# A change to a kernel

A Trainium2 kernel in Tile. Each change is traced through the code before it is run; then its result is given, and at the end why.

## The inputs

From the reference program:

~~~python
D_MODEL = 1024
BATCH = 1
SEQ = 1024
DEPTH = 1
N_META = 16
BLOCK = 128
PAD = BLOCK - N_META
WINDOW = 128
A_HEADS = 8
A_KV_HEADS = 2
A_HEAD_DIM = 64
B_HEADS = 8
B_HEAD_DIM = 64
B_Q_RANK = 256
B_KV_RANK = 128
IDX_HEADS = 4
IDX_DIM = 64
TOPK_MAX = 256
N_BUCKETS = 32
MAX_DISTANCE = 128
TOTAL_HEADS = A_HEADS + B_HEADS
D_FF = -(-8 * D_MODEL // (3 * 256)) * 256
EPS = 1e-6
NEG = -1e30
IN_WIDTHS = (A_HEADS * A_HEAD_DIM, A_KV_HEADS * A_HEAD_DIM, A_KV_HEADS * A_HEAD_DIM,
             B_Q_RANK, B_KV_RANK, IDX_HEADS * IDX_DIM, IDX_DIM, IDX_HEADS, 2 * D_MODEL)
IN_SPLITS = tuple(sum(IN_WIDTHS[:i + 1]) for i in range(len(IN_WIDTHS) - 1))
D_IN = sum(IN_WIDTHS)
kernel_name = "hybrid_gated_swa_sink_dsa_mla_block"
_drawn_inputs = setup_inputs
def setup_inputs(seed: int = 0) -> dict:
    key = jax.random.key(seed)
    ks = jax.random.split(key, 24)
    f32 = jnp.float32
    def dense(k, shape, fan_in):
        return jax.random.normal(k, shape, f32) * (fan_in ** -0.5)
    def gain(k, shape):
        return 1.0 + 0.05 * jax.random.normal(k, shape, f32)
    return {
        "x": jax.random.normal(ks[0], (BATCH, SEQ, D_MODEL), f32),
        "meta_tokens": jax.random.normal(ks[1], (N_META, D_MODEL), f32),
        "attn_norm_g": gain(ks[2], (DEPTH, D_MODEL)),
        "w_in": dense(ks[3], (DEPTH, D_MODEL, D_IN), D_MODEL),
        "b_gates": 0.02 * jax.random.normal(ks[4], (DEPTH, 2 * D_MODEL), f32),
        "q_norm_g": gain(ks[5], (DEPTH, B_Q_RANK)),
        "kv_norm_g": gain(ks[6], (DEPTH, B_KV_RANK)),
        "w_uq": dense(ks[7], (DEPTH, B_Q_RANK, B_HEADS * B_HEAD_DIM), B_Q_RANK),
        "w_uk": dense(ks[8], (DEPTH, B_KV_RANK, B_HEADS, B_HEAD_DIM), B_KV_RANK),
        "w_uv": dense(ks[9], (DEPTH, B_KV_RANK, B_HEADS, B_HEAD_DIM), B_KV_RANK),
        "idx_k_ln_g": gain(ks[10], (DEPTH, IDX_DIM)),
        "idx_k_ln_b": 0.02 * jax.random.normal(ks[11], (DEPTH, IDX_DIM), f32),
        "sinks": 0.5 * jax.random.normal(ks[12], (DEPTH, A_HEADS), f32),
        "rel_bias": 0.2 * jax.random.normal(ks[13], (N_BUCKETS, TOTAL_HEADS), f32),
        "w_branch_a": dense(ks[14], (DEPTH, A_HEADS * A_HEAD_DIM, D_MODEL), A_HEADS * A_HEAD_DIM),
        "w_branch_b": dense(ks[15], (DEPTH, B_HEADS * B_HEAD_DIM, D_MODEL), B_HEADS * B_HEAD_DIM),
        "w_out": dense(ks[16], (DEPTH, D_MODEL, D_MODEL), D_MODEL),
        "ffn_norm_g": gain(ks[17], (DEPTH, D_MODEL)),
        "w_ffn_gate": dense(ks[18], (DEPTH, D_MODEL, D_FF), D_MODEL),
        "w_ffn_up": dense(ks[19], (DEPTH, D_MODEL, D_FF), D_MODEL),
        "w_ffn_down": dense(ks[20], (DEPTH, D_FF, D_MODEL), D_FF),
        "final_norm_g": gain(ks[21], (D_MODEL,)),
    }
def setup_inputs(seed=0):
    import zlib
    import numpy as np
    out = dict(_drawn_inputs(seed))
    spreads = {}
    factors = {'attn_norm_g': 3.31,
     'b_gates': 8.0,
     'q_norm_g': 8.0,
     'kv_norm_g': 7.14,
     'idx_k_ln_g': 5.895,
     'idx_k_ln_b': 8.0,
     'sinks': 64.0,
     'rel_bias': 2.898,
     'ffn_norm_g': 6.502}
    for name, (base, spread) in spreads.items():
        noise = np.random.default_rng([zlib.crc32(name.encode()), seed]).standard_normal(out[name].shape)
        drawn = base * np.exp(spread * noise) if base else spread * noise
        out[name] = jnp.asarray(drawn.astype(out[name].dtype))
    for name, factor in factors.items():
        out[name] = (out[name] * factor).astype(out[name].dtype)
    return out
~~~

## The kernel

This version passes the check below. Parts that the changes do not touch are left out, as marked.

~~~python
from contextlib import ExitStack
import numpy as np
import concourse.bass as bass
from concourse import mybir
from concourse.masks import make_identity
F32 = mybir.dt.float32
F32R = mybir.dt.float32r
BF = mybir.dt.bfloat16
I32 = mybir.dt.int32
AF = mybir.ActivationFunctionType
ALU = mybir.AluOpType
AX = mybir.AxisListType
PSUM = bass.MemoryType.PSUM
DRAM = bass.MemoryType.DRAM
P = 128
D = 1024
KC = D // P
T = 1024
NB = T // P
NM = 16
C = NM + T
# ... lines 22 to 26 left out
EPS = 1e-6
NBUCK = 32
NT = 383
UNIT = 1024
# ... lines 31 to 33 left out
def width(j):
    return NM + P * (j + 1)
def pieces(n):
# ... lines 37 to 40 left out
        n -= step
    out.append(n)
    out = out[::-1]
    res, at = [], 0
    for s in out:
# ... lines 46 to 66 stand in the diff
        nc = self.nc
        if scale is None:
            nc.scalar.copy(hi, ps)
        else:
            nc.scalar.activation(hi, ps, AF.Copy, scale=scale)
        if lo_pool:
            nc.gpsimd.tensor_sub(lo, ps, hi.bitcast(F32))
        elif scale is None:
            nc.vector.tensor_sub(lo, ps, hi.bitcast(F32))
        else:
            nc.vector.scalar_tensor_tensor(lo, ps, scale, hi.bitcast(F32), op0=ALU.mult, op1=ALU.subtract)
    def spread(self, ps, hi, lo, scale):
        nc = self.nc
        hv = hi.rearrange("p (m e) q -> p m e q", e=2)
        lv = lo.rearrange("p (m e) q -> p m e q", e=2)
# ... lines 82 to 115 stand in the diff
            nc.gpsimd.tensor_sub(t[2], t[0], t[1].bitcast(F32))
            out += [(t[1][:, k, :], t[2][:, k, :]) for k in range(kn)]
        return out
    def mm3(self, ps, terms, start=True, stop=True):
        nc = self.nc
        n = len(terms)
        for i, (lh, ll, rh, rl) in enumerate(terms):
            nc.tensor.matmul(ps, lh, rh, start=start and i == 0, stop=False)
            nc.tensor.matmul(ps, lh, rl, start=False, stop=False)
            nc.tensor.matmul(ps, ll, rh, start=False, stop=stop and i == n - 1)
    def rsqrt(self, pool, v, n, tag):
        nc = self.nc
        y = pool.tile([P, n], F32, name=f"{tag}_y", tag=f"{tag}_y", bufs=1)
        a = pool.tile([P, n], F32, name=f"{tag}_a", tag=f"{tag}_a", bufs=1)
        yi = y.bitcast(I32)
        nc.vector.tensor_scalar(yi, v.bitcast(I32), 1, None, op0=ALU.logical_shift_right)
        nc.vector.tensor_scalar(yi, yi, -1.0, float(0x5F3759DF), op0=ALU.mult, op1=ALU.add)
        for _ in range(3):
            nc.vector.tensor_mul(a, y, y)
            nc.vector.scalar_tensor_tensor(a, a, -0.5, v, op0=ALU.mult, op1=ALU.mult)
            nc.vector.scalar_tensor_tensor(y, a, 1.5, y, op0=ALU.add, op1=ALU.mult)
        return y
    def run(self):
        self.phase1()
        self.phase_b()
        self.phase_mix()
        self.phase_ffn()
    def setup(self, tmp):
        nc, I, const = self.nc, self.I, self.const
# ... lines 145 to 151 left out
        self.zero = const.tile([P, 1], F32, name="zero")
        nc.vector.memset(self.zero, 0.0)
        raw = tmp.tile([rows, P], F32, name="vraw")
        at = 0
# ... lines 156 to 163 left out
        nc.scalar.dma_start(self.sink, I["sinks"].to_broadcast([P, 8]))
        pt = self.tp.tile([P, 512], F32, name="tp", tag="tp")
        nc.tensor.transpose(pt[:, :rows], raw, self.ident[:rows, :rows])
        nc.vector.tensor_copy(self.vec, pt[:, :rows])
        pt = self.tp.tile([P, 512], F32, name="tp", tag="tp")
# ... lines 169 to 171 left out
        nc.vector.tensor_scalar(self.vec[:, g:g + 16], self.vec[:, g:g + 16], 0.5, None, op0=ALU.mult)
        g = self.col["q_norm_g"]
        nc.vector.tensor_scalar(self.vec[:, g:g + 2], self.vec[:, g:g + 2], 0.125, None, op0=ALU.mult)
    def bias_tables(self, tmp):
        nc, I = self.nc, self.I
        self.bias_dram = [self.dr.tile([P, 8, NT], F32, name=f"bias_dram{k}") for k in range(2)]
        hot = tmp.tile([NBUCK, 2, NT], F32, name="hot")
# ... lines 179 to 196 stand in the diff
        self.nc.sync.dma_start(dst, skew)
    def phase1(self):
        nc, I = self.nc, self.I
        self.bqkv_dram = self.dr.tile([P, NB + 1, 384], F32, name="bqkv_dram")
        self.gate_dram = self.dr.tile([16, P, T], F32, name="gate_dram")
        self.oa_dram = self.dr.tile([P, 4, T], F32, name="oa_dram")
# ... lines 203 to 212 stand in the diff
            self.scores = [None] + [scp.tile([P, width(j)], F32, name=f"score{j}") for j in range(1, NB)]
# ... lines 214 to 232 stand in the diff
        self.xtiles = {}
        for b in (0, 1, 2, 3, NB, 4, 5, 6, 7):
            n = NM if b == NB else P
            t = self.xtiles[b] = xp.tile([n, D], F32, name=f"x{b}")
            nc.sync.dma_start(t, I["meta_tokens"] if b == NB else I["x"][0][P * b:P * b + P, :])
    def norm_x(self, xp):
        nc, I = self.nc, self.I
        gcol = self.col["attn_norm_g"]
        tiles = self.xtiles
        st = [xp.tile([P, 5], F32, name=f"ss{h}") for h in range(2)]
# ... lines 243 to 245 left out
        for half in range(2):
            blocks = list(range(4 * half, 4 * half + 4)) + ([NB] if half == 0 else [])
            ss = st[half]
# ... lines 249 to 256 left out
            for k in range(KC):
                pt = self.tp.tile([P, 512], F32, name="tp", tag="tp")
                for i in range(4):
                    nc.tensor.transpose(pt[:, P * i:P * i + P], tiles[4 * half + i][:, P * k:P * k + P], self.ident)
                cols = slice(NM + 512 * half, NM + 512 * half + 512)
                self.split(pt, self.xt_hi[:, k, cols], self.xt_lo[:, k, cols], scale=self.vec[:, gcol + k:gcol + k + 1])
            if half == 0:
                pt = self.tp.tile([P, 512], F32, name="tp", tag="tp")
                for k in range(KC):
                    nc.tensor.transpose(pt[:, NM * k:NM * k + NM], tiles[NB][:, P * k:P * k + P], self.ident[:NM, :NM])
                mv = xp.tile([P, KC, NM], F32, name="mv")
                nc.vector.tensor_mul(mv, pt[:, :P].rearrange("p (k t) -> p k t", k=KC),
                                     self.vec[:, gcol:gcol + KC].unsqueeze(2).to_broadcast([P, KC, NM]))
                self.split(mv, self.xt_hi[:, :, :NM], self.xt_lo[:, :, :NM])
    def tok(self, b):
        return slice(0, NM) if b == NB else slice(NM + P * b, NM + P * b + P)
    def x_terms(self, b, w, wcols):
        c = self.tok(b)
        return [(self.xt_hi[:, k, c], self.xt_lo[:, k, c], w[k][0][:, wcols], w[k][1][:, wcols]) for k in range(KC)]
    def win(self, lo, n):
# ... lines 277 to 283 stand in the diff
        iq = ip.tile([P, NB, 256], F32, name="iq")
        for b in [NB] + list(range(NB)):
            n = NM if b == NB else P
            ps = self.mm.tile([P, 512], F32, name="ps", tag="ps")
            lo = 68 if b == NB else 0
            self.mm3(ps[:n, lo:324], self.x_terms(b, w, slice(lo, 324)))
# ... lines 290 to 292 left out
            nc.vector.tensor_scalar(iw[:, b, :], ps[:, 320:324], 1.0 / 16, None, op0=ALU.mult)
            if b == 0:
                continue
            nc.scalar.copy(iq[:, b, :], ps[:, :256])
        NBP = NB + 1
        mu = ip.tile([P, NBP], F32, name="mu")
# ... lines 299 to 305 stand in the diff
        nc.vector.tensor_scalar(var, var, 1.0 / 64, EPS, op0=ALU.mult, op1=ALU.add)
        r = self.rsqrt(ip, var, NBP, "rk")
        ikd = ip.tile([P, NBP, 2, 64], F32, name="ikd")
# ... lines 309 to 315 stand in the diff
            for i, b in enumerate(bs):
                nc.tensor.transpose(pt[:, n * i:n * i + n], ikd[:n, b].rearrange("p o d -> p (o d)"), self.ident[:n, :n])
            c = slice(self.tok(bs[0]).start, self.tok(bs[-1]).stop)
            nc.vector.tensor_scalar(val[:, c], pt[:, :n * len(bs)], self.lnT[:, 0:1], self.lnT[:, 1:2], op0=ALU.mult, op1=ALU.add)
            nc.scalar.copy(ikT[:, c], val[:, c])
# ... lines 321 to 327 stand in the diff
                nc.tensor.transpose(pt[:, P * h:P * h + P], dup[:, h].rearrange("p o d -> p (o d)"), self.ident)
            iqt = [ip.tile([P, 4, P], F32R, name=nm, tag=nm, bufs=2) for nm in ("iqh", "iql")]
            self.split(pt.rearrange("p (h q) -> p h q", h=4), *iqt)
            for h in range(4):
                r = ip.tile([P, C], F32, name="relu", tag="relu", bufs=2)
                for at, n in pieces(W):
                    ps = self.sp.tile([P, 512], F32, name="s", tag="s")
                    nc.tensor.matmul(ps[:, :n], iqt[0][:, h, :], ikT[:, at:at + n], start=True, stop=False)
                    nc.tensor.matmul(ps[:, :n], iqt[1][:, h, :], ikT[:, at:at + n], start=False, stop=True)
                    nc.scalar.activation(r[:, at:at + n], ps[:, :n], AF.Relu)
                wcol = iw[:, j, h:h + 1]
                s = self.scores[j]
                if h == 0:
                    nc.vector.tensor_scalar(s, r[:, :W], wcol, None, op0=ALU.mult)
                else:
                    nc.vector.scalar_tensor_tensor(s, r[:, :W], wcol, s, op0=ALU.mult, op1=ALU.add)
            self.causal(self.scores[j][:, W - P:], P, 0, LOW)
    def causal(self, ap, n, off, fill):
        self.nc.gpsimd.affine_select(out=ap, in_=ap, pattern=[[-1, n]], compare_op=ALU.is_ge, fill=fill, base=off, channel_multiplier=1)
    def window_masks(self):
        b = self.bt_a
        g = self.nc.gpsimd
        g.affine_select(out=b, in_=b, pattern=[[0, 8], [-1, 256]], compare_op=ALU.is_ge, fill=NEG, base=P, channel_multiplier=1)
        g.affine_select(out=b, in_=b, pattern=[[0, 8], [1, 256]], compare_op=ALU.is_gt, fill=NEG, base=0, channel_multiplier=-1)
# ... lines 352 to 359 stand in the diff
        nc.vector.memset(ss, 1.0)
        for b in [NB] + list(range(NB)):
            n = NM if b == NB else P
            ps = self.mm.tile([P, 512], F32, name="ps", tag="ps")
            self.mm3(ps[:n, :256], self.x_terms(b, wa, slice(0, 256)))
            self.mm3(ps[:n, 256:], self.x_terms(b, wb, slice(0, 256)))
            src = ps[:n, :P].rearrange("p (h d) -> p h d", h=2)
            self.split(src, va[:n, b, :, 0, :], va[:n, b, :, 1, :])
            raw = ap.tile([P, 384], F32, name="bqkv", tag="pa", bufs=2)
            nc.scalar.activation(raw[:n, :256], ps[:n, P:384], AF.Square, accum_out=ss[:n, b, 0:1])
            nc.scalar.activation(raw[:n, 256:], ps[:n, 384:], AF.Square, accum_out=ss[:n, b, 1:2])
            sb = ss[:, b, :]
            nc.vector.tensor_scalar(sb[:, 0:1], sb[:, 0:1], 1.0 / 256, EPS, op0=ALU.mult, op1=ALU.add)
            nc.vector.tensor_scalar(sb[:, 1:2], sb[:, 1:2], 1.0 / 128, EPS, op0=ALU.mult, op1=ALU.add)
            r = self.rsqrt(ap, sb, 2, "rb")
            nc.vector.tensor_scalar(raw[:n, :256], ps[:n, P:384], r[:n, 0:1], None, op0=ALU.mult)
            nc.vector.tensor_scalar(raw[:n, 256:], ps[:n, 384:], r[:n, 1:2], None, op0=ALU.mult)
            nc.sync.dma_start(self.bqkv_dram[:n, b, :], raw[:n, :])
    def feature_cols(self, ps, w, wcols, lo, n):
        self.mm3(ps, [(w[k][0][:, wcols], w[k][1][:, wcols], self.xt_hi[:, k, lo:lo + n], self.xt_lo[:, k, lo:lo + n])
# ... lines 380 to 400 stand in the diff
                for m in range(2):
                    self.feature_cols(ps[:, m, :], wq, slice(P * m, P * m + P), NM + 256 * u, 256)
                self.spread(ps, qhi, qlo[0], 0.125)
                for b in range(2 * u, 2 * u + 2):
                    self.window_block(ap, g, b, (qhi, qlo[0]), ka[g])
    def window_block(self, ap, g, b, q, ka):
        nc = self.nc
        qc = slice(P * (b % 2), P * (b % 2) + P)
        W = 144 if b == 0 else 256
        k0 = NM + P * (b - 1) if b else 0
        pr = ap.tile([P, 4, 256], F32, name="pa", tag="pa", bufs=2)
        mx = ap.tile([P, 4], F32, name="mxa", tag="mxa", bufs=2)
        for hp in range(2):
            ps = self.sp.tile([P, 512], F32, name="s", tag="s")
# ... lines 415 to 422 stand in the diff
        es = ap.tile([P, 4], F32, name="esa", tag="esa", bufs=2)
        nm = ap.tile([P, 4], F32, name="nma", tag="nma", bufs=2)
        su = ap.tile([P, 4], F32, name="sua", tag="sua", bufs=2)
        nc.vector.tensor_scalar(nm, mx, -1.0, None, op0=ALU.mult)
        nc.vector.tensor_add(es, self.sink[:, 4 * g:4 * g + 4], nm)
        nc.scalar.activation(es, es, AF.Exp)
        for h in range(4):
            nc.scalar.activation(pr[:, h, :W], pr[:, h, :W], AF.Exp, bias=nm[:, h:h + 1], accum_out=su[:, h:h + 1])
        nc.vector.tensor_add(su, su, es)
        nc.vector.reciprocal(su, su)
        for h in range(4):
            nc.gpsimd.tensor_scalar(pr[:, h, :W], pr[:, h, :W], su[:, h:h + 1], 1.0, op0=ALU.mult, op1=ALU.mult)
        acc = self.pv.tile([P, 512], F32, name="pv", tag="pv")
        tiles = [(NB, 0, NM), (0, NM, P)] if b == 0 else [(b - 1, 0, P), (b, P, P)]
        for i, (blk, at, n) in enumerate(tiles):
            pt = self.tp.tile([P, 512], F32, name="tp", tag="tp")
# ... lines 439 to 451 left out
    def merge_heads(self, pool, acc, o):
        nc = self.nc
        _, nh, nq = acc.shape
# ... lines 455 to 460 left out
    def select_topk(self, ap):
# ... lines 462 to 476 left out
        def count(js, op, at=None):
            for j in js:
                junk = ap.tile([P, C], BF, name="cj", tag="cj", bufs=1)
                nc.vector.tensor_scalar(junk[:, :width(j)], self.scores[j], (thr if at is None else at)[:, j - 1:j], None,
                                        op0=op, op1=ALU.add, accum_out=cnt[:, j - 1:j])
        def signs(js):
            for j in js:
                junk = ap.tile([P, C], BF, name="sj", tag="sj", bufs=1)
                nc.scalar.activation(junk[:, :width(j)], self.scores[j], AF.Sign, bias=thr[:, j - 1:j], scale=-1.0,
                                     accum_out=cnt[:, j - 1:j])
# ... lines 487 to 500 left out
        def flush(ap_):
            a_ = aux[:, :ap_.shape[1]]
            nc.vector.scalar_tensor_tensor(a_, ap_, -1.0, ap_, op0=ALU.mult, op1=ALU.max)
            nc.vector.scalar_tensor_tensor(ap_, a_, 1.1754944e-38, ap_, op0=ALU.is_ge, op1=ALU.mult)
        flush(thr)
        up = ap.tile([P, n], F32, name="up")
        nc.vector.scalar_tensor_tensor(up, thr, -1.0, thr, op0=ALU.mult, op1=ALU.max)
        nc.vector.scalar_tensor_tensor(up, up, 1.2 * 2.0 ** -24, thr, op0=ALU.mult, op1=ALU.add)
# ... lines 509 to 513 left out
        nc.vector.scalar_tensor_tensor(ua, ca, float(TOPK), ua, op0=ALU.is_ge, op1=ALU.mult)
        nc.vector.tensor_add(ta, ta, ua)
        count(range(1, NB), ALU.is_gt)
        nc.vector.tensor_scalar(cnt, cnt, -1.0, float(TOPK), op0=ALU.mult, op1=ALU.add)
        for j in range(1, NB):
# ... lines 519 to 526 stand in the diff
            nc.vector.scalar_tensor_tensor(eq[:, :W], s, t, eq[:, :W], op0=ALU.is_gt, op1=ALU.add)
            nc.vector.tensor_scalar(self.mask[j], eq[:, :W], -1.0, -NEG, op0=ALU.add, op1=ALU.mult)
            self.causal(self.mask[j][:, W - P:], P, 0, NEG)
    def gates(self):
# ... lines 531 to 555 stand in the diff
        self.clear(self.vm.rearrange("p h d -> p (h d)"))
        self.kvp = self.b_es.enter_context(self.pool("kv"))
        self.kv0 = self.keys_values(self.kvp, 0)
# ... lines 559 to 568 stand in the diff
            qlo = [wp.tile([P, 4, 256], F32R, name=f"qlo{k}") for k in range(2)]
            for t in qlo:
                self.clear_lo(t)
            self.unit = 0
            for g in range(2):
                kb, vb = self.keys_values(self.kvp, 1) if g else self.kv0
                for sb in range(4):
                    self.sparse_block(wp, g, sb, kb, vb, pm, qlo[sb % 2])
        self.b_es.close()
        self.mask_es.close()
    def latents(self, bp, lp):
        nc = self.nc
        qn = [bp.tile([P, 2, T], F32R, name=f"qn{k}") for k in range(2)]
        ck = [bp.tile([P, C], F32R, name=f"ck{k}") for k in range(2)]
        gq, gk = self.col["q_norm_g"], self.col["kv_norm_g"]
        for bs in ([NB], [0, 1, 2, 3], [4, 5, 6, 7]):
            n = NM if bs[0] == NB else P
            raw = lp.tile([P, 4, 384], F32, name="braw", tag="braw", bufs=2)
            nc.sync.dma_start(raw[:n, :len(bs), :], self.bqkv_dram[:n, bs[0]:bs[-1] + 1, :])
            for c in range(3):
                if n == NM and c < 2:
                    continue
                pt = self.tp.tile([P, 512], F32, name="tp", tag="tp")
                for i, b in enumerate(bs):
                    nc.tensor.transpose(pt[:, n * i:n * i + n], raw[:n, i, P * c:P * c + P], self.ident[:n, :n])
                if c < 2:
                    cols = slice(P * bs[0], P * bs[-1] + P)
                    self.split(pt, qn[0][:, c, cols], qn[1][:, c, cols], scale=self.vec[:, gq + c:gq + c + 1])
                else:
                    cols = slice(self.tok(bs[0]).start, self.tok(bs[-1]).stop)
                    self.split(pt[:, :n * len(bs)], ck[0][:, cols], ck[1][:, cols], scale=self.vec[:, gk:gk + 1])
        return qn, ck
    def keys_values(self, bp, g):
        nc = self.nc
        ck, wuk, wuv = self.lat[1], self.wuk, self.wuv
        kb = bp.tile([P, 4, C], F32R, name="kb", tag="kb")
        vb = bp.tile([P, NB, 4, 2, 64], F32R, name="vb", tag="vb")
        for m in range(2):
            wc = slice(256 * g + P * m, 256 * g + P * m + P)
            at = 0
            for n in SPL:
# ... lines 610 to 616 stand in the diff
            ps = self.mm.tile([P, 2, 256], F32, name="ps", tag="ps")
            n = NM if b == NB else P
            for i in range(1 if b == NB else 2):
                c = self.tok(b + i)
                self.mm3(ps[:n, i, :], [(ck[0][:, c], ck[1][:, c], wuv[0][0][:, wc], wuv[0][1][:, wc])])
            if b == NB:
                vm = self.vm.rearrange("p (m e) (o d) -> p m e o d", e=2, o=2)
                src = ps[:NM, 0, :].rearrange("p (m e d) -> p m e d", e=2, d=64)
                for e in range(2):
                    t = bp.tile([NM, 2, 2, 64], F32R, name=f"vt{e}", tag=f"vt{e}", bufs=1)
                    self.split(src[:, :, e, :], t[:, :, 0, :], t[:, :, 1, :])
                    nc.scalar.copy(vm[32 * e:32 * e + NM, :, e], t.bitcast(F32))
            else:
                src = ps.rearrange("p b (h d) -> p b h d", h=4)
                self.split(src, vb[:, b:b + 2, :, 0, :], vb[:, b:b + 2, :, 1, :])
        return kb, vb
    def sparse_block(self, wp, g, sb, kb, vb, pm, qlo):
        nc = self.nc
        qn, wuq = self.lat[0], self.wuq
        col = 256 * sb
        qhi = wp.tile([P, 4, 256], F32R, name="qhi", tag="qhi", bufs=2)
        ps = self.mm.tile([P, 2, 256], F32, name="ps", tag="ps")
        for m in range(2):
            wc = slice(256 * g + P * m, 256 * g + P * m + P)
            self.mm3(ps[:, m, :], [(wuq[k][0][:, wc], wuq[k][1][:, wc], qn[0][:, k, col:col + 256], qn[1][:, k, col:col + 256])
# ... lines 642 to 644 left out
        for par in range(2):
            j = 2 * sb + par
            nw = min(256, width(j))
            t = wp.tile([P, 4, 256], F32, name=f"near{par}", tag=f"near{par}", bufs=1)
            nc.gpsimd.tensor_add(t[:, :, :nw], self.bt_b[:, 4 * g:4 * g + 4, 256 - nw:],
                                 self.mask[j][:, width(j) - nw:].unsqueeze(1).to_broadcast([P, 4, nw]))
            near.append(t)
        for pair in range(2):
            pmq = wp.tile([P, 2, 64], F32, name="pmq", tag="pmq", bufs=2)
            nc.gpsimd.memset(pmq, 0.0)
# ... lines 655 to 661 stand in the diff
    def softmax_row(self, wp, j, q, h, qc, kb, near, p, pmq):
        nc = self.nc
        W = width(j)
        nw = min(256, W)
        st = wp.tile([P, 4], F32, name="st", tag="st", bufs=6)
        init = LOW
        for at, n in pieces(W):
            ps = self.sp.tile([P, 512], F32, name="s", tag="s")
            for k in range(2):
                nc.tensor.matmul(ps[:, :n], q[k][:, h, qc:qc + P], kb[:, h, at:at + n], start=k == 0, stop=k == 1)
            cut = max(at, min(at + n, W - nw))
            for lo, hi in ((at, cut), (cut, at + n)):
                if lo == hi:
# ... lines 675 to 682 left out
        for dst, src in ((pmq, p[:, :NM]), (p[:, NM:W], p[:, NM:W])):
            nc.gpsimd.tensor_scalar(dst, src, st[:, 3:4], 1.0, op0=ALU.mult, op1=ALU.mult)
    def weighted_values(self, bp2, g, sb, pair, prs, pmq, vb, pm):
# ... lines 686 to 688 left out
        acc = self.pv.tile([P, 2, 256], F32, name="pv", tag="pv")
        pt = self.tp.tile([P, 512], F32, name="tp", tag="tp")
        for par in range(2):
            nc.tensor.transpose(pt[:64, P * par:P * par + P], pmq[:, par, :], self.ident)
        self.split(pt[:64, :256], pmt[0][:64], pmt[1][:64])
        for e in range(2):
            h = 2 * pair + e
            for r in range(0, 2 * sb + 2, 2):
                last = r == 2 * sb
                pt = self.tp.tile([P, 512], F32, name="tp", tag="tp")
# ... lines 699 to 702 left out
                t = [bp2.tile([P, 512], F32R, name=nm, tag=nm, bufs=3) for nm in ("pth", "ptl")]
                self.split(pt[:, :n], t[0][:, :n], t[1][:, :n])
# ... lines 705 to 711 left out
            for k in range(2):
                nc.tensor.matmul(acc[:, e, :], self.vm[:, h, :], pmt[k], start=False, stop=k == 1)
        o = bp2.tile([P, 1, 256], F32, name="o", tag="o", bufs=2)
        self.merge_heads(bp2, acc, o)
        self.split(o[:, 0, :], *[t[:, 2 * g + pair, 256 * sb:256 * sb + 256] for t in self.ob], lo_pool=True)
# ... lines 717 to 722 stand in the diff
            with self.pool("mixw", side="right") as op:
                oa = [op.tile([P, 4, T], F32R, name=f"oa{k}") for k in range(2)]
                for c in range(4):
                    raw = op.tile([P, T], F32, name="oraw", tag="oraw", bufs=1)
                    nc.sync.dma_start(raw, self.oa_dram[:, c, :])
                    self.split(raw, oa[0][:, c, :], oa[1][:, c, :], lo_pool=True)
                o = [oa, self.ob]
                for m in range(KC):
                    if m % 2 == 0:
                        w = [self.weights(wp, I[nm][0][:, P * m:P * m + 256].rearrange("(k p) n -> p k n", p=P))
                             for nm in ("w_branch_a", "w_branch_b")]
                    mc = slice(P * (m % 2), P * (m % 2) + P)
                    for half in range(2):
                        hc = slice(512 * half, 512 * half + 512)
                        s = []
                        for br in range(2):
                            gt = op.tile([P, 512], F32, name=f"g{br}", tag=f"g{br}", bufs=2)
                            nc.sync.dma_start(gt, self.gate_dram[8 * br + m, :, hc])
                            ps = self.mm.tile([P, 512], F32, name="ps", tag="ps")
# ... lines 742 to 757 left out
                        ps = self.mm.tile([P, 512], F32, name="ps", tag="ps")
# ... lines 759 to 761 left out
    def row_scale(self, pool, blocks, tag):
        nc = self.nc
        n = len(blocks)
        ss = pool.tile([P, n], F32, name=f"{tag}_ss", tag=f"{tag}_ss")
# ... lines 766 to 770 left out
    def phase_ffn(self):
        nc, I = self.nc, self.I
# ... lines 773 to 775 left out
        with self.pool("fw") as wp:
            for half in range(2):
# ... lines 778 to 783 left out
                for k in range(KC):
                    pt = self.tp.tile([P, 512], F32, name="tp", tag="tp")
                    for i in range(4):
                        nc.tensor.transpose(pt[:, P * i:P * i + P], xs[i][:, P * k:P * k + P], self.ident)
                    cols = slice(512 * half, 512 * half + 512)
# ... lines 789 to 791 left out
            for f0 in range(0, NF, G):
# ... lines 793 to 796 left out
                for i, half in order:
                    hc = slice(512 * half, 512 * half + 512)
                    pg, pu = [self.mm.tile([P, 512], F32, name="ps", tag="ps") for _ in range(2)]
# ... lines 800 to 804 left out
                    self.split(sg, act[0][:, i, hc], act[1][:, i, hc])
                wd = self.weights(w2, I["w_ffn_down"][0][P * f0:P * (f0 + G), :].rearrange("(k p) n -> p k n", p=P))
                for b in range(NB):
                    bc = slice(P * b, P * b + P)
                    for nh in range(2):
                        nc_ = slice(512 * nh, 512 * nh + 512)
                        ps = self.sp.tile([P, 512], F32, name="s", tag="s")
                        self.mm3(ps, [(act[0][:, i, bc], act[1][:, i, bc], wd[i][0][:, nc_], wd[i][1][:, nc_]) for i in range(G)])
                        h = self.h1[:, b, nc_]
                        nc.vector.tensor_add(h, ps, h)
                    if f0 + G == NF:
                        r = self.row_scale(wp, [b], f"rf{b % 2}")
                        y = wp.tile([P, D], F32, name="y", tag=f"xs{b % 2}", bufs=1)
# ... lines 818 to 823 stand in the diff
def bucket_onehot():
    d = np.maximum(255 - np.arange(NT), 0)
    half = NBUCK // 2
    large = half + (np.log(np.maximum(d, 1).astype(np.float32) / half) / np.float32(np.log(128 / half)) * (NBUCK - half)).astype(np.int32)
    b = np.where(d < half, d, np.minimum(large, NBUCK - 1))
    hot = np.zeros((NBUCK, 2, NT), np.float32)
    hot[b, :, np.arange(NT)] = 1.0
    hot[NBUCK - 1, 1, :] -= 1.0
    return hot
def kernel(**inputs):
# ... lines 834 to 839 left out
    I = {k: nc.dram_tensor(f"in_{k}", a.shape, mybir.dt.from_np(a.dtype), kind="ExternalInput").ap() for k, a in arrays.items()}
# ... lines 841 to 845 left out
~~~

## The check

Each version is built for the chip and then run in the instruction-level simulator with its race detector on. The run must end, and the outputs must be finite and agree with the reference within bounds. A version can fail by a data race, a semaphore race, a deadlock, NaN or inf, wrong values, a read of memory that it has not written, or a refusal by the build. The simulator fills memory that was never written with NaN and refuses most reads of bytes that still belong to an earlier tile. Tile gives a tile its slot at its first write; tiles of one tag take their slots in the order in which the code first writes them, while other ready work may be reordered; a deadlock over slots is found when the kernel is built. The race detector takes semaphore waits and drains, with what follows from them, as order. Queue order serves between TensorE's matmuls and transposes, except in the row-tile case below; on another engine it does not order a compute instruction's write after an earlier compute instruction's read, whatever the distance. It also counts as data races, when nothing orders them, two engines on one PSUM bank and 32-partition quadrant, reads included; two matmuls from different row tiles of one tiling mode into one bank and quadrant; and two Pool instructions in which different Q7 cores both read or both write the same 16 partitions, the cores being counted from each operand's start partition. A wait on an engine's compute instruction covers its earlier compute instructions. Most reads of SBUF or PSUM bytes last written under another tensor's name are refused, padding included.

## Change 1, to the kernel above

~~~diff
--- before.py
+++ after.py
@@ -46,21 +46,22 @@
         res.append((at, s))
         at += s
     return res
-def block_kernel(tc, nc, I, out, dbg=None):
-    dbg = dbg or {}
+def block_kernel(tc, nc, I, out):
     es = ExitStack()
     with es:
-        mm = es.enter_context(tc.tile_pool(name="mm", bufs=3, space=PSUM))
-        sp = es.enter_context(tc.tile_pool(name="sp", bufs=2, space=PSUM))
-        tp = es.enter_context(tc.tile_pool(name="tp", bufs=2, space=PSUM))
-        pv = es.enter_context(tc.tile_pool(name="pv", bufs=1, space=PSUM))
         dr = es.enter_context(tc.tile_pool(name="dr", bufs=1, space=DRAM))
         const = es.enter_context(tc.tile_pool(name="const", bufs=1))
-        Program(tc, nc, I, out, dbg, mm, sp, tp, pv, dr, const).run()
+        Program(tc, nc, I, out, dr, const).run()
 class Program:
-    def __init__(self, tc, nc, I, out, dbg, mm, sp, tp, pv, dr, const):
-        self.tc, self.nc, self.I, self.out, self.dbg = tc, nc, I, out, dbg
-        self.mm, self.sp, self.tp, self.pv, self.dr, self.const = mm, sp, tp, pv, dr, const
+    def __init__(self, tc, nc, I, out, dr, const):
+        self.tc, self.nc, self.I, self.out, self.dr, self.const = tc, nc, I, out, dr, const
+        self.ps_es = ExitStack()
+    def psum(self, mm, sp, tp, pv):
+        self.ps_es.close()
+        for name, n in (("mm", mm), ("sp", sp), ("tp", tp), ("pv", pv)):
+            if n:
+                pool = self.ps_es.enter_context(self.tc.tile_pool(name=name, bufs=n, space=PSUM, reuse_waits="tile"))
+                setattr(self, name, pool)
     def pool(self, name, bufs=1, side=None):
         return self.tc.tile_pool(name=name, bufs=bufs, side=side, reuse_waits="tile")
     def split(self, ps, hi, lo, scale=None, lo_pool=False):
@@ -82,34 +83,33 @@
         for e in range(2):
             own, other = slice(64 * e, 64 * e + 64), slice(64 - 64 * e, 128 - 64 * e)
             nc.scalar.activation(hv[own, :, e, :], ps[own], AF.Copy, scale=scale)
-            nc.vector.scalar_tensor_tensor(lv[own, :, e, :], ps[own], scale, hv[own, :, e, :].bitcast(F32),
+            nc.vector.scalar_tensor_tensor(lv[:64, :, e, :], ps[own], scale, hv[own, :, e, :].bitcast(F32),
                                            op0=ALU.mult, op1=ALU.subtract)
             nc.gpsimd.tensor_scalar(hv[other, :, e, :], hv[own, :, e, :].bitcast(F32), 1.0, 1.0, op0=ALU.mult, op1=ALU.mult)
     def clear(self, ap):
         self.nc.gpsimd.tensor_copy(ap, self.zero.to_broadcast([P, ap.shape[1]]))
     def clear_lo(self, lo):
-        lv = lo.rearrange("p (m e) q -> p m e q", e=2)
-        for e in range(2):
-            other = slice(64 - 64 * e, 128 - 64 * e)
-            for m in range(lv.shape[1]):
-                self.nc.gpsimd.tensor_copy(lv[other, m, e, :], self.zero[other].to_broadcast([64, lv.shape[3]]))
-    def stack(self, ps, own, hi_at, dst):
-        nc = self.nc
-        h, l = slice(64 * hi_at, 64 * hi_at + 64), slice(64 - 64 * hi_at, 128 - 64 * hi_at)
-        nc.scalar.copy(dst[h], ps[own])
-        nc.vector.tensor_sub(dst[l], ps[own], dst[h].bitcast(F32))
-    def weights(self, pool, src, tag="w", bufs=None, raw_pool=None):
+        v = lo.rearrange("p h q -> p (h q)")[64:]
+        self.nc.gpsimd.tensor_copy(v, self.zero[64:].to_broadcast([64, v.shape[1]]))
+    def stack(self, ps, own, dst):
+        nc = self.nc
+        if own.start == 0:
+            nc.scalar.copy(dst[:64], ps[own])
+            nc.vector.tensor_sub(dst[64:], ps[own], dst[:64].bitcast(F32))
+        else:
+            nc.scalar.copy(dst[64:], ps[own])
+            nc.gpsimd.tensor_scalar(dst[:64], dst[64:].bitcast(F32), 1.0, 1.0, op0=ALU.mult, op1=ALU.mult)
+            nc.vector.tensor_sub(dst[64:], ps[own], dst[64:].bitcast(F32))
+    def weights(self, pool, src, tag="w", unit=UNIT, raw_bufs=2, bufs=None):
         nc = self.nc
         p, kc, n = src.shape
-        per = min(kc, max(1, UNIT // n))
+        per = min(kc, max(1, unit // n))
         out = []
         for k0 in range(0, kc, per):
             kn = min(per, kc - k0)
             t = []
-            for nm, dt in (("raw", F32), ("hi", F32R), ("lo", F32R)):
-                pl, tg, bf = (raw_pool or pool, "w", 2) if nm == "raw" else (pool, tag, bufs)
-                size = UNIT if tg == "w" else per * n
-                tl = pl.tile([p, size], dt, name=f"{tg}_{nm}", tag=f"{tg}_{nm}", bufs=bf)
+            for nm, dt, bf in (("raw", F32, raw_bufs), ("hi", F32R, bufs), ("lo", F32R, bufs)):
+                tl = pool.tile([p, unit], dt, name=f"{tag}_{nm}", tag=f"{tag}_{nm}", bufs=bf)
                 t.append(tl[:, :kn * n].rearrange("p (k n) -> p k n", k=kn))
             nc.sync.dma_start(t[0], src[:, k0:k0 + kn, :])
             nc.scalar.copy(t[1], t[0])
@@ -179,18 +179,12 @@
         nc.scalar.dma_start(hot, I["c_hot"])
         rb = tmp.tile([NBUCK, 16], F32, name="rb")
         nc.scalar.dma_start(rb, I["rel_bias"])
-        rbb = tmp.tile([NBUCK, 16, P], F32, name="rbb")
-        nc.vector.tensor_copy(rbb, rb.unsqueeze(2).to_broadcast([NBUCK, 16, P]))
         for k in range(2):
-            tv = tmp.tile([P, 8, NT], F32, name="tv", tag="tv")
-            for h in range(8):
-                ps = self.mm.tile([P, 512], F32, name="ps", tag="ps")
-                nc.tensor.matmul(ps[:, :NT], rbb[:, 8 * k + h, :], hot[:, k, :], start=True, stop=True)
-                if h % 2:
-                    nc.scalar.copy(tv[:, h, :], ps[:, :NT])
-                else:
-                    nc.vector.tensor_copy(tv[:, h, :], ps[:, :NT])
-            nc.sync.dma_start(self.bias_dram[k], tv)
+            ps = self.sp.tile([P, 512], F32, name="s", tag="s")
+            nc.tensor.matmul(ps[:8, :NT], rb[:, 8 * k:8 * k + 8], hot[:, k, :], start=True, stop=True)
+            tv = tmp.tile([8, NT], F32, name="tv", tag="tv", bufs=2)
+            nc.vector.tensor_copy(tv, ps[:8, :NT])
+            nc.scalar.dma_start(self.bias_dram[k].rearrange("p h n -> h p n"), tv.unsqueeze(1).to_broadcast([8, P, NT]))
     def load_bias(self, dst, k):
         src = self.bias_dram[k][:, :, :]
         skew = bass.AP(tensor=src.tensor, offset=src.offset + 127, ap=[[8 * NT - 1, P], [NT, 8], [1, 256]])
@@ -203,10 +197,10 @@
         self.mask_es = ExitStack()
         maskp = self.mask_es.enter_context(self.pool("mask"))
         self.mask = [maskp.tile([P, width(j)], BF, name=f"mask{j}") for j in range(NB)]
+        self.psum(3, 2, 2, 1)
         self.xt_es = ExitStack()
         xtp = self.xt_es.enter_context(self.pool("xt", side="right"))
-        self.wp = self.xt_es.enter_context(self.pool("w1", bufs=4, side="right"))
-        self.gp = self.xt_es.enter_context(self.pool("gt", bufs=2, side="right"))
+        self.wp = self.xt_es.enter_context(self.pool("w1", side="right"))
         self.xt_hi = xtp.tile([P, KC, C], F32R, name="xt_hi")
         self.xt_lo = xtp.tile([P, KC, C], F32R, name="xt_lo")
         with self.pool("scores") as scp:
@@ -214,19 +208,19 @@
             with self.pool("x") as xp, self.pool("setup") as tmp:
                 self.load_x(xp)
                 self.setup(tmp)
+                self.bias_tables(tmp)
                 self.norm_x(xp)
-                self.bias_tables(tmp)
-            with self.pool("bta") as bta:
-                with self.pool("idx") as ip:
-                    self.indexer(ip)
+            with self.pool("idx") as ip:
+                self.indexer(ip)
+            with self.pool("topk") as tk:
                 with self.pool("swa") as ap:
-                    self.bt_a = bta.tile([P, 8, 256], F32, name="bt_a")
+                    self.bt_a = ap.tile([P, 8, 256], F32, name="bt_a")
                     self.load_bias(self.bt_a, 0)
                     self.window_masks()
                     self.proj_tokens(ap)
                     self.window_attention(ap)
-                    self.select_topk(ap)
                     self.gates()
+                self.select_topk(tk)
         self.after_gates()
     def load_x(self, xp):
         nc, I = self.nc, self.I
@@ -277,7 +271,7 @@
         return self.I["w_in"][0][:, lo:lo + n].rearrange("(k p) n -> p k n", p=P)
     def indexer(self, ip):
         nc, I = self.nc, self.I
-        w = self.weights(self.wp, self.win(1152, 324))
+        w = self.weights(ip, self.win(1152, 324), unit=648, bufs=4)
         ik = ip.tile([P, NB + 1, 64], F32, name="ik")
         nc.gpsimd.memset(ik[:, NB, :], 0.0)
         iw = ip.tile([P, NB, 4], F32, name="iw")
@@ -299,7 +293,7 @@
         nc.vector.tensor_reduce(mu, ik, axis=AX.X, op=ALU.add)
         nc.vector.tensor_scalar(mu, mu, 1.0 / 64, None, op0=ALU.mult)
         nc.vector.tensor_sub(ik, ik, mu.unsqueeze(2).to_broadcast([P, NBP, 64]))
-        sq = ip.tile([P, NBP, 64], F32, name="sq")
+        sq = ip.tile([P, NBP, 64], F32, name="sq", tag="relu", bufs=2)
         nc.vector.tensor_mul(sq, ik, ik)
         var = ip.tile([P, NBP], F32, name="var")
         nc.vector.tensor_reduce(var, sq, axis=AX.X, op=ALU.add)
@@ -309,7 +303,7 @@
         for o in range(2):
             nc.vector.tensor_mul(ikd[:, :, o, :], ik, r.unsqueeze(2).to_broadcast([P, NBP, 64]))
         ikT = ip.tile([P, C], F32R, name="ikT")
-        val = ip.tile([P, C], F32, name="ikval")
+        val = ip.tile([P, C], F32, name="ikval", tag="relu", bufs=2)
         for bs in ([NB], [0, 1, 2, 3], [4, 5, 6, 7]):
             pt = self.tp.tile([P, 512], F32, name="tp", tag="tp")
             n = NM if bs[0] == NB else P
@@ -321,7 +315,7 @@
             nc.vector.tensor_sub(ikT[64:, c], val[64:, c], ikT[64:, c].bitcast(F32))
         for j in range(1, NB):
             W = width(j)
-            dup = ip.tile([P, 4, 2, 64], F32, name="iqd", tag="iqd", bufs=2)
+            dup = ip.tile([P, 4, 2, 64], F32, name="iqd", tag="iqd", bufs=1)
             nc.gpsimd.tensor_copy(dup, iq[:, j, :].rearrange("p (h d) -> p h d", h=4).unsqueeze(2).to_broadcast([P, 4, 2, 64]))
             pt = self.tp.tile([P, 512], F32, name="tp", tag="tp")
             for h in range(4):
@@ -352,8 +346,8 @@
     def proj_tokens(self, ap):
         nc = self.nc
         NBP = NB + 1
-        wa = self.weights(self.wp, self.win(640, 256))
-        wb = self.weights(self.wp, self.win(896, 256))
+        wa = self.weights(self.wp, self.win(640, 256), tag="wa", unit=512, bufs=4)
+        wb = self.weights(self.wp, self.win(896, 256), tag="wa", unit=512, bufs=4)
         va = self.va = ap.tile([P, NBP, 2, 2, 64], F32R, name="va")
         self.clear(va[:, NB].rearrange("p g o d -> p (g o d)"))
         ss = ap.tile([P, NBP, 2], F32, name="ssq")
@@ -380,21 +374,20 @@
                       for k in range(KC)])
     def window_attention(self, ap):
         nc = self.nc
-        wk = self.weights(self.wp, self.win(512, 128))
-        ka = [[ap.tile([P, C], F32R, name=f"ka{g}{o}") for o in range(2)] for g in range(2)]
+        wk = self.weights(self.wp, self.win(512, 128), tag="wa", unit=512, bufs=4)
+        ka = [ap.tile([P, C], F32R, name=f"ka{g}") for g in range(2)]
         at = 0
         for n in SPL:
             ps = self.mm.tile([P, 512], F32, name="ps", tag="ps")
             self.feature_cols(ps[:, :n], wk, slice(0, P), at, n)
             for g in range(2):
-                for o in range(2):
-                    self.stack(ps[:, :n], slice(64 * g, 64 * g + 64), o, ka[g][o][:, at:at + n])
+                self.stack(ps[:, :n], slice(64 * g, 64 * g + 64), ka[g][:, at:at + n])
             at += n
         qlo = [ap.tile([P, 4, 256], F32R, name=f"qlo{k}") for k in range(1)]
         for t in qlo:
             self.clear_lo(t)
         for g in range(2):
-            wq = self.weights(self.wp, self.win(256 * g, 256))
+            wq = self.weights(self.wp, self.win(256 * g, 256), tag="wa", unit=512, bufs=4)
             for u in range(4):
                 qhi = ap.tile([P, 4, 256], F32R, name="qhi", tag="qhi", bufs=1)
                 ps = self.mm.tile([P, 2, 256], F32, name="ps", tag="ps")
@@ -415,8 +408,8 @@
             for e in range(2):
                 h = 2 * hp + e
                 s = ps[:, 256 * e:256 * e + W]
-                nc.tensor.matmul(s, q[0][:, h, qc], ka[e][:, k0:k0 + W], start=True, stop=False)
-                nc.tensor.matmul(s, q[1][:, h, qc], ka[e][:, k0:k0 + W], start=False, stop=True)
+                nc.tensor.matmul(s, q[0][:, h, qc], ka[:, k0:k0 + W], start=True, stop=False)
+                nc.tensor.matmul(s, q[1][:, h, qc], ka[:, k0:k0 + W], start=False, stop=True)
                 nc.vector.tensor_tensor_reduce(out=pr[:, h, :W], in0=s, in1=self.bt_a[:, 4 * g + h, 256 - W:], scale=1.0,
                                                scalar=self.sink[:, 4 * g + h:4 * g + h + 1], op0=ALU.add, op1=ALU.max,
                                                accum_out=mx[:, h:h + 1])
@@ -519,8 +512,8 @@
             W = width(j)
             s = self.scores[j]
             t = thr[:, j - 1:j]
-            eq = ap.tile([P, C], BF, name="cj", tag="cj", bufs=1)
-            rank = ap.tile([P, C], mybir.dt.int16, name="rank", tag="pa", bufs=2)
+            eq = ap.tile([P, C], BF, name="sj", tag="sj", bufs=1)
+            rank = ap.tile([P, C], mybir.dt.int16, name="rank", tag="rank", bufs=1)
             nc.vector.tensor_scalar(eq[:, :W], s, t, None, op0=ALU.is_equal)
             nc.vector.tensor_tensor_scan(rank[:, :W], eq[:, :W], eq[:, :W], 0.0, op0=ALU.add, op1=ALU.max)
             nc.vector.scalar_tensor_tensor(eq[:, :W], rank[:, :W], cnt[:, j - 1:j], eq[:, :W], op0=ALU.is_le, op1=ALU.mult)
@@ -531,25 +524,22 @@
         nc = self.nc
         b0 = self.col["b_gates"]
         for u in range(8):
-            w = self.weights(self.wp, self.win(1476 + 256 * u, 256))
+            w = self.weights(self.wp, self.win(1476 + 256 * u, 256), unit=512, bufs=6)
             for m in range(2):
                 c = 2 * u + m
                 for half in range(2):
                     ps = self.mm.tile([P, 512], F32, name="ps", tag="ps")
                     self.feature_cols(ps, w, slice(P * m, P * m + P), NM + 512 * half, 512)
-                    t = self.gp.tile([P, 512], F32, name="gt", tag="gt")
+                    t = self.wp.tile([P, 512], F32, name="gt", tag="gt", bufs=2)
                     nc.scalar.activation(t, ps, AF.Tanh, scale=0.5, bias=self.vec[:, b0 + c:b0 + c + 1])
                     nc.sync.dma_start(self.gate_dram[c, :, 512 * half:512 * half + 512], t)
     def after_gates(self):
         nc, I = self.nc, self.I
         self.b_es = ExitStack()
         bp = self.bp = self.b_es.enter_context(self.pool("sla"))
-        self.bt_b = bp.tile([P, 8, 256], F32, name="bt_b")
-        self.load_bias(self.bt_b, 1)
-        wr = lambda a, tag: self.weights(bp, a, tag, raw_pool=self.wp)
-        self.wuq = wr(I["w_uq"][0].rearrange("(k p) n -> p k n", p=P), "wuq")
-        self.wuk = wr(I["w_uk"].rearrange("o c h d -> c o (h d)"), "wuk")
-        self.wuv = wr(I["w_uv"].rearrange("o c h d -> c o (h d)"), "wuv")
+        self.wuq = self.weights(bp, I["w_uq"][0].rearrange("(k p) n -> p k n", p=P), unit=512, bufs=4, raw_bufs=1)
+        self.wuk = self.weights(bp, I["w_uk"].rearrange("o c h d -> c o (h d)"), unit=512, bufs=4, raw_bufs=1)
+        self.wuv = self.weights(bp, I["w_uv"].rearrange("o c h d -> c o (h d)"), unit=512, bufs=4, raw_bufs=1)
         with self.pool("slr") as lp:
             self.lat = self.latents(bp, lp)
         self.vm = bp.tile([P, 4, P], F32R, name="vm")
@@ -559,10 +549,13 @@
         self.xt_es.close()
     def phase_b(self):
         nc, I = self.nc, self.I
+        self.psum(1, 3, 2, 2)
         self.ob_es = ExitStack()
         obp = self.ob_es.enter_context(self.pool("ob", side="right"))
         self.ob = [obp.tile([P, 4, T], F32R, name=f"ob{k}") for k in range(2)]
         with self.pool("slb", side="right") as wp:
+            self.bt_b = wp.tile([P, 8, 256], F32, name="bt_b")
+            self.load_bias(self.bt_b, 1)
             pm = [wp.tile([P, 256], F32R, name=f"pm{k}") for k in range(4)]
             for t in pm:
                 self.clear(t)
@@ -610,7 +603,7 @@
                 ps = self.mm.tile([P, 512], F32, name="ps", tag="ps")
                 self.mm3(ps[:, :n], [(wuk[0][0][:, wc], wuk[0][1][:, wc], ck[0][:, at:at + n], ck[1][:, at:at + n])])
                 for e in range(2):
-                    self.stack(ps[:, :n], slice(64 * e, 64 * e + 64), e, kb[:, 2 * m + e, at:at + n])
+                    self.stack(ps[:, :n], slice(64 * e, 64 * e + 64), kb[:, 2 * m + e, at:at + n])
                 at += n
         wc = slice(256 * g, 256 * g + 256)
         for b in [NB] + list(range(0, NB, 2)):
@@ -655,7 +648,7 @@
             prs = {}
             for e in range(2):
                 for par in range(2):
-                    p = prs[par, e] = wp.tile([P, C], F32, name="pb", tag="pb", bufs=6)
+                    p = prs[par, e] = wp.tile([P, C], F32, name="pb", tag="pb", bufs=8)
                     self.softmax_row(wp, 2 * sb + par, (qhi, qlo), 2 * pair + e, P * par, kb, near[par], p,
                                      pmq[:, par, 32 * e:32 * e + NM])
             self.weighted_values(wp, g, sb, pair, prs, pmq, vb, pm)
@@ -717,6 +710,7 @@
     def phase_mix(self):
         nc, I = self.nc, self.I
         self.h_es = ExitStack()
+        self.psum(4, 3, 1, 0)
         wp = self.wp = self.h_es.enter_context(self.pool("w2", bufs=4))
         with self.pool("mixed") as mp:
             mx = [mp.tile([P, KC, T], F32R, name=f"mx{k}") for k in range(2)]
@@ -818,6 +812,7 @@
                         nc.vector.scalar_tensor_tensor(y, self.h1[:, b, :], r[:, 0:1], gb, op0=ALU.mult, op1=ALU.mult)
                         nc.sync.dma_start(self.out[0, P * b:P * b + P, :], y)
         self.h_es.close()
+        self.ps_es.close()
 _INS = ["x", "meta_tokens", "attn_norm_g", "w_in", "b_gates", "q_norm_g", "kv_norm_g", "w_uq", "w_uk", "w_uv",
         "idx_k_ln_g", "idx_k_ln_b", "sinks", "rel_bias", "w_branch_a", "w_branch_b", "w_out", "ffn_norm_g",
         "w_ffn_gate", "w_ffn_up", "w_ffn_down", "final_norm_g"]
~~~

### Trace

1. Hunks in order.
 - `block_kernel`/`Program`: four PSUM pools move into `psum(mm, sp, tp, pv)`; `dbg` is dropped.
 - `spread`, `clear_lo`, `stack`: the low part of q goes to rows 0–63, and k is stacked as hi on 0–63 and lo on 64–127.
 - `weights`: new `unit`, `raw_bufs`, `bufs`; tile size is `[p, unit]`, tags are `{tag}_raw/_hi/_lo`.
 - `bias_tables`: an 8-row matmul into an `sp` bank, then a broadcast DMA to `bias_dram`.
 - `phase1`: `psum(3, 2, 2, 1)`, pool `w1` without `bufs=4`, no `gt` pool, new `topk` pool, `select_topk` after `gates`.
 - `indexer`: weights in `ip` with unit 648; `sq` and `ikval` share tag `relu`; `iqd` has one buffer.
 - `proj_tokens`: `wa` and `wb` use tag `wa`, unit 512, bufs 4. `window_attention`: the same tag for `wk` and `wq`, and one `ka` per g.
 - `select_topk`: tags `sj` and `rank`. `gates`: tag `w`, bufs 6. `after_gates`: three weights under tag `w`, bufs 4.
 - `phase_b`: `psum(1, 3, 2, 2)`, `bt_b` in `slb`, `pb` bufs 8. `phase_mix`: `psum(4, 3, 1, 0)`.

2. PSUM banks. 3+2+2+1 = 8, 1+3+2+2 = 8, 4+3+1 = 8, and the Trainium skill's PSUM page gives 8 banks of 2 KiB per partition. The first `psum` call stands before `setup`, whose `self.tp.tile` is the first use. The printed lines of `phase_mix` and `phase_ffn` use only `mm`, `sp` and `tp`, so zero `pv` is covered. With `mm` at 1 in phase B, `sparse_block` holds one `ps` and `keys_values` finishes each with `stack` or `split`. The `pg, pu` pair in the FFN needs two of four.

3. The q and k layout. In `spread` with e=1, `own` is 64–127: hi is written to `hv[64:]`, `lv[:64]` gets `ps[64:]*scale - hi`, and Pool copies hi to `hv[:64]`. With e=0, lo goes to `lv[:64]` and hi is copied to 64–127. So each head has hi on both halves and lo on the lower one. `clear_lo` zeroes `[64:]` of the flattened tile, exactly the rows `spread` never writes.
 In `stack` with `own.start == 64`, hi goes to `dst[64:]`, Pool copies it to `dst[:64]`, and Vector then overwrites `dst[64:]` with `ps - hi`. Could the overwrite precede the Pool read? Tile tracks that write-after-read on one tile. The product is qhi·khi + qhi·klo + qlo·khi for both parities. The single `ka[g]` and `kb[:, 2*m+e]` match it.

4. Bias tables. `rb[:, 8*k:8*k+8]` is [32, 8] and `hot[:, k, :]` is [32, 383], giving `ps[:8, :383]`, one bank. `tv` is [8, 383], written in full. The DMA destination is h, p, n with 8·128·383 elements and the source repeats over p; the DMA page permits a repeating source. The table in DRAM has the same contents as before, so `load_bias` reads written bytes.

5. Space while the indexer runs, in bytes per partition. Mask: 4736·2 = 9472. xt: 2·8·1040·4 = 66560. Scores: 4592·4 = 18368. `w1`: tag `wa` 10·2048 = 20480, tag `w` (2+6+6)·2048 = 28672, `gt` 4096, together 53248. `ip`: weights 10·2592 = 25920, `ik` 2304, `iw` 128, `iq` 8192, four small tiles 256, `ikd` 4608, `ikT` 4160, `relu` 8320, `iqd` 2048, `iqh`/`iql` 8192, together 64128. The sum is 211776 against about 212,800 (about 208 KiB by the SBUF page). `const` must then fit in about 1,000: the identity takes 512, and `vec`, `zero`, `sink` and `lnT` a few hundred. Some `const` lines are left out; the printed ones fit, narrowly.
 During `swa` the printed tiles and `topk` come to about 196 KB, roughly 2 KB more than before. Unseen tiles prevent an exact total.

6. `indexer` slots. n = 324, unit 648, so `per` = 2 and kc = 8 gives 4 chunks. With `bufs=4`, hi and lo each hold all four. `sq`, `ikval` and the `r` tiles take two `relu` slots in turn; `sq` ends at the reduce and `val` ends before the head loop needs the second reuse. No cycle.

7. `proj_tokens` slots. The lines are `wa = self.weights(self.wp, self.win(640, 256), tag="wa", unit=512, bufs=4)` and the same for `wb`.
 For each call n = 256 and `per = min(8, max(1, 512 // 256))` = 2, so k0 = 0, 2, 4, 6: four `wa_hi` and four `wa_lo` tiles. Two calls need eight of each, and the tag has four slots. Before the change UNIT was 1024, per = 4, two chunks per call, so 2+2 = 4 filled four slots exactly.
 Can a `wa` chunk be released before `wb` is needed? The loop over nine blocks reads `wa` through `self.mm3(ps[:n, :256], self.x_terms(b, wa, ...))` and `wb` through `self.mm3(ps[:n, 256:], self.x_terms(b, wb, ...))`. All k from 0 to 7 are used in each block, so chunk 0 of `wa` has its last reader in block 7, the ninth trip.

8. Could reordering rescue it by running all nine `wa` groups first? Each group writes its own `ps` from `self.mm`, which has 3 slots. A `ps` is freed only after `nc.vector.tensor_scalar(raw[:n, 256:], ps[:n, 384:], ...)`, which needs the `wb` columns.
 So blocks NB, 0 and 1 can start their `wa` halves; block 2 waits for a `ps` slot, that slot waits for the `wb` matmuls, those wait for the hi copy `nc.scalar.copy(t[1], t[0])` of `wb` chunk 0, that copy waits for a `wa_hi` slot, and that slot waits for block 7's `wa` matmuls. The cycle is closed.
 First writes go in code order within a tag, so the four slots necessarily hold the chunks of `wa`. `wa_lo` repeats the same cycle.

9. Remaining weights. `wk`: n = 128, per = 4, 2 chunks, dead before g = 0's `wq` needs its third slot; each `wq` has 4 chunks and the two g are sequential. `gates`: 4 chunks of 6 slots per u, each u finishing before older slots are required. `after_gates`: `w_uq` 2 tiles, `w_uk` 1, `w_uv` 1, together exactly 4; raw with one slot is freed after each `lo`. `select_topk`: `eq` and `rank` have one buffer each and end inside one j. None of these blocks.

10. Weighing. The `wa`/`wb` shortage holds on every schedule and needs no unseen line: eight simultaneously live tiles, four slots, three `ps` banks for nine blocks. The narrow indexer space sum is the only rival and its printed part fits. The forecast is a slot deadlock in `proj_tokens`, found while the kernel is built.

Verdict before the run: it deadlocks (chance of passing: 3 in 100).

### Result

The version deadlocked.

~~~text
DeadlockException: Deadlock detected!
Tile wa_raw_1093 (needed by I-1096, InstDMACopy from kernel.py::114) is waiting for a slot of tag 'wa_raw' (without tag= or offset=, a tile's tag is its name) of pool 'w1' (bufs=2); all of that tag's slots are held by wa_raw_1081, wa_raw_1087.
Tile wa_hi_1082 (needed by I-1085, InstTensorCopy from kernel.py::115) is waiting for a slot of tag 'wa_hi' (without tag= or offset=, a tile's tag is its name) of pool 'w1' (bufs=4); all of that tag's slots are held by wa_hi_1058, wa_hi_1064, wa_hi_1070, wa_hi_1076.
Tile w_raw_3611 (needed by I-3614, InstDMACopy from kernel.py::114) is waiting for a slot of tag 'w_raw' (without tag= or offset=, a tile's tag is its name) of pool 'w1' (bufs=2); all of that tag's slots are held by w_raw_3487, w_raw_3493.
Tile w_hi_3488 (needed by I-3491, InstTensorCopy from kernel.py::115) is waiting for a slot of tag 'w_hi' (without tag= or offset=, a tile's tag is its name) of pool 'w1' (bufs=6); all of that tag's slots are held by w_hi_3340, w_hi_3346, w_hi_3352, w_hi_3358, w_hi_3476, w_hi_3482.
Tile ps_1325 (needed by I-1326, InstMatmult from kernel.py::123) is waiting for a slot of tag 'ps' (without tag= or offset=, a tile's tag is its name) of pool 'mm' (bufs=3); all of that tag's slots are held by ps_1109, ps_1181, ps_1253.
If the tiles on a line above must be live at the same time, raise bufs= for their tag or give some of them another tag.
  line 837, in kernel: with tile.TileContext(nc) as tc:
~~~

## Trying a fix

Steps 7 and 8 found this fault: `wa_hi_1058` to `wa_hi_1076` are the chunks of `wa`, `wa_hi_1082` is the first of `wb`, and `ps_1325` waits behind three started blocks. The blocked `w_hi_3488` follows from it. `wb` needs four other slots; tag `w` has six, idle until `gates`.

~~~diff
--- before.py
+++ after.py
@@ -348,5 +348,5 @@
         NBP = NB + 1
         wa = self.weights(self.wp, self.win(640, 256), tag="wa", unit=512, bufs=4)
-        wb = self.weights(self.wp, self.win(896, 256), tag="wa", unit=512, bufs=4)
+        wb = self.weights(self.wp, self.win(896, 256), unit=512, bufs=6)
         va = self.va = ap.tile([P, NBP, 2, 2, 64], F32R, name="va")
         self.clear(va[:, NB].rearrange("p g o d -> p (g o d)"))
~~~

`wa` fills its four slots and `wb` takes four of the six under tag `w`, so every block can finish. `gates` gets these slots back after the ninth block, and `wk` those of `wa`. No byte is added, whereas eight `wa` slots would add 16384 where step 5 leaves about 1,000. What remains is a fault that the deadlock hid. Chance of passing: 76 in 100.

The patched version passed the check.

The pass confirms that four other slots for `wb` break the cycle and that the backlog under `w` was no fault of its own; the patched version was not run on a chip. The patch cures the fault and adds no tile memory. It gives up part of the early loading for `gates`: two of the six slots stay free while `wb` lives. `after_gates` has exactly four tiles for four slots and needs no mending.

## Why change 1 failed

Tiles that are live at the same time must fit their tag's slots, which are filled in code order, as the check's account of Tile says. Before the change, `weights` used UNIT = 1024, so the calls for `wa` and `wb` made two chunks each, and the two sets together filled four slots exactly. `unit=512` doubled the chunks while the count of four stayed.

On a chip. The build stops while the instructions are being ordered, so no program exists and nothing reaches a chip.

The trace in hindsight. Steps 7 and 8 decided it, and they hold: the run reported that shortage and that cycle. Step 1 has a slip that bears on nothing: it lists `bufs` among the new parameters of `weights`, but the older signature already had `bufs=None`; only `unit` and `raw_bufs` are new. Step 5 left a doubt about space, because some `const` lines and `swa` tiles are not printed. The patched version adds no tile and no slot, and it builds and passes, so that doubt is settled. The `w_hi` tag that step 9 cleared does appear in the message, but the patched version passes with `gates` unchanged and its tag shared, so step 9 was right that it does not block by itself.

To carry over. When a change shrinks the unit of a chunked weight load, recount the chunks of all calls on that tag that one loop reads together, and compare them with `bufs`, since a halved unit can double the live tiles.
